# A change to a kernel

A Trainium2 kernel in Tile. Each change is traced through the code before it is run; then its result is given, and at the end why.

## The inputs

From the reference program:

~~~python
D_MODEL = 1024
BATCH = 1
SEQ = 512
DEPTH = 2
N_MIXERS = 2
N_A_LAYERS = (DEPTH + 1) // 2
N_B_LAYERS = DEPTH // 2
HG_EXPAND = 128
HG_HEADS = D_MODEL // HG_EXPAND
HG_KDIM = HG_EXPAND
HG_VDIM = D_MODEL // HG_HEADS
HG_CHUNK = 32
ATT_HEAD_DIM = 128
ATT_HEADS = D_MODEL // ATT_HEAD_DIM
DILATED_GROUPS = ((128, 1), (512, 4), (2048, 16))
N_GROUPS = len(DILATED_GROUPS)
ATT_QKV_COLS = N_GROUPS * 3 * ATT_HEADS * ATT_HEAD_DIM
ROPE_THETA = 500000.0
ROPE_DIM = ATT_HEAD_DIM // 4
D_FF = -(-(8 * D_MODEL) // (3 * 256)) * 256
NORM_EPS = 1e-6
kernel_name = 'hybrid_hgrn2_dilated_attn_block'
_drawn_inputs = setup_inputs
def setup_inputs(seed: int = 0) -> dict:
    key = jax.random.key(seed)
    ks = jax.random.split(key, 16)
    D = D_MODEL
    nrm = jax.random.normal
    x = nrm(ks[0], (BATCH, SEQ, D), jnp.float32)
    c = nrm(ks[1], (BATCH, D), jnp.float32)
    offset = jax.random.randint(ks[2], (BATCH, 1), 0, 1024, dtype=jnp.int32)
    positions = offset + jnp.arange(SEQ, dtype=jnp.int32)[None, :]
    ada_w = nrm(ks[3], (DEPTH, D, 6 * D), jnp.float32) * (0.5 * D ** -0.5)
    ada_b = nrm(ks[4], (DEPTH, 6 * D), jnp.float32) * 0.02
    norm_g = 1.0 + 0.05 * nrm(ks[5], (DEPTH, 4, D), jnp.float32)
    hgrn_w_in = nrm(ks[6], (N_A_LAYERS, D, 4 * D), jnp.float32) * D ** -0.5
    hgrn_lower_bounds = 1.0 + 0.5 * nrm(ks[7], (N_A_LAYERS, D), jnp.float32)
    hgrn_norm_g = 1.0 + 0.05 * nrm(ks[8], (N_A_LAYERS, D), jnp.float32)
    hgrn_w_out = nrm(ks[9], (N_A_LAYERS, D, D), jnp.float32) * D ** -0.5
    attn_w_in = nrm(ks[10], (N_B_LAYERS, D, ATT_QKV_COLS), jnp.float32) * D ** -0.5
    attn_w_out = nrm(ks[11], (N_B_LAYERS, D, D), jnp.float32) * D ** -0.5
    ffn_w_in = nrm(ks[12], (DEPTH, D, 2 * D_FF), jnp.float32) * D ** -0.5
    ffn_w_out = nrm(ks[13], (DEPTH, D_FF, D), jnp.float32) * D_FF ** -0.5
    return {'x': x, 'c': c, 'positions': positions, 'ada_w': ada_w, 'ada_b': ada_b,
            'norm_g': norm_g, 'hgrn_w_in': hgrn_w_in, 'hgrn_lower_bounds': hgrn_lower_bounds,
            'hgrn_norm_g': hgrn_norm_g, 'hgrn_w_out': hgrn_w_out, 'attn_w_in': attn_w_in,
            'attn_w_out': attn_w_out, 'ffn_w_in': ffn_w_in, 'ffn_w_out': ffn_w_out}
def setup_inputs(seed=0):
    import zlib
    import numpy as np
    out = dict(_drawn_inputs(seed))
    spreads = {}
    factors = {}
    for name, (base, spread) in spreads.items():
        noise = np.random.default_rng([zlib.crc32(name.encode()), seed]).standard_normal(out[name].shape)
        drawn = base * np.exp(spread * noise) if base else spread * noise
        out[name] = jnp.asarray(drawn.astype(out[name].dtype))
    for name, factor in factors.items():
        out[name] = (out[name] * factor).astype(out[name].dtype)
    return out
~~~

## The kernel

This version passes the check below. Parts that the changes do not touch are left out, as marked.

~~~python
from contextlib import ExitStack
import heapq
import numpy as np
import concourse.bass as bass
import concourse.tile as tile
from concourse import mybir
from concourse.masks import make_identity
F32 = mybir.dt.float32
F32R = mybir.dt.float32r
I32 = mybir.dt.int32
AF = mybir.ActivationFunctionType
OP = mybir.AluOpType
P = 128
S = 512
D = 1024
KT = D // P
NT = S // P
DFF = 2816
NF = DFF // P
# ... lines 20 to 22 left out
ORDERED = {mybir.EngineType.PE, mybir.EngineType.Activation, mybir.EngineType.DVE, mybir.EngineType.Pool}
# ... lines 24 to 31 left out
class Stream:
    def __init__(self, nc, pool, items, raws, parts):
        self.nc, self.pool, self.items, self.raws, self.parts = nc, pool, items, raws, parts
        self.loaded = 0
        self.done = 0
        self.raw = {}
        self.ready = []
        self.wpos = [i for i, it in enumerate(items) if it[0] == "w"]
        self.taken = 0
# ... lines 41 to 45 left out
        t = self.pool.tile([P, 2048], F32, name=f"raw{i}", tag="raw", bufs=self.raws)
# ... lines 47 to 59 left out
        self.raw[i] = t
    def fill(self, most=99):
        real = lambda i: self.items[i][1] is not None
        while self.loaded < len(self.items) and sum(map(real, range(self.done, self.loaded))) + real(self.loaded) <= self.raws:
            if most == 0:
                return
            most -= 1
            self._load(self.loaded)
            self.loaded += 1
# ... lines 69 to 83 left out
    def pieces(self, n, flat=False):
        i = self.done
        t = self.raw.pop(i)
        hi, lo = self.places(i)
        self.ready.append((hi, lo))
        self.done += 1
        rows = 1 if flat else KT
        size = 2048 // rows // n
        cut = lambda a, k: a.rearrange("p (k c) -> p k c", k=rows)[:, :, k * size:(k + 1) * size]
        def pair(k):
            return (lambda: self.nc.scalar.copy(cut(hi, k), cut(t, k)),
                    lambda: self.nc.vector.tensor_sub(cut(lo, k), cut(t, k), cut(hi, k).bitcast(F32)))
        return [pair(k) for k in range(n)]
# ... lines 97 to 101 left out
    def places(self, i, first=0):
# ... lines 103 to 107 left out
    def take(self, ahead=None):
        ahead = self.parts - 1 if ahead is None else ahead
        k = min(self.taken + ahead, len(self.wpos) - 1)
        stop = next((i for i in range(self.done, len(self.items)) if self.items[i][0] in WHOLE), len(self.items))
        self.process_to(min(self.wpos[k] + 1, stop))
        if k == len(self.wpos) - 1:
            self.process_to(stop)
        self.taken += 1
        return self.ready.pop(0)
class Plan:
    LATE = {"PE": 0.55, "DMA": 0.3}
    def __init__(self):
        self.tasks, self.names, self.seq = [], {}, {}
    def add(self, eng, cost, fn=None, r=(), w=(), goal=None, late=None, urgent=False, other=None):
        t = dict(id=len(self.tasks), eng=eng, cost=cost, fn=fn, goal=goal, urgent=urgent, other=other,
                 late=self.LATE.get(eng, 0.08) if late is None else late, deps=set(), outs=[])
        for keys, writes in ((r, False), (w, True)):
            for key in keys:
                base, sub = key[:2], key[2:]
                n = self.names.setdefault(base, {"made": None, "subs": {}})
                if n["made"] is not None:
                    t["deps"].add(n["made"])
                s = n["subs"].setdefault(sub, [None, []])
                if s[0] is not None:
                    t["deps"].add(s[0])
                if writes:
                    t["deps"].update(s[1])
                    n["subs"][sub] = [t["id"], []]
                else:
                    s[1].append(t["id"])
        t["deps"].discard(t["id"])
        self.tasks.append(t)
        return t["id"]
    def place(self, tag, bufs, make):
        k = self.seq[tag] = self.seq.get(tag, -1) + 1
        base = (tag, k % bufs)
        n = self.names.setdefault(base, {"made": None, "subs": {}})
        t = self.add(None, 0.0, None, w=[("order", tag)])
        deps = self.tasks[t]["deps"]
        for last, readers in n["subs"].values():
            deps.update(readers + ([] if last is None else [last]))
        if n["made"] is not None:
            deps.add(n["made"])
        self.names[base] = {"made": t, "subs": {}}
        box = []
        self.tasks[t]["fn"] = lambda e: box.append(make())
        return Place(base, box)
    def run(self):
# ... lines 156 to 164 left out
        left = {t["id"]: len(t["deps"]) for t in ts}
        ready, free, wait, done, now = {}, {}, {}, [], 0.0
        events = []
        def finish(t, at):
            for o in t["outs"]:
                u = ts[o]
                late = 0.0 if u["eng"] == t["eng"] else t["late"]
# ... lines 172 to 176 left out
        def enter(t):
            wait.setdefault(t["eng"], []).append(t["id"])
            if t["other"]:
                wait.setdefault(t["other"][0], []).append(t["id"])
# ... lines 181 to 185 left out
        while events:
            now = heapq.heappop(events)
            moved = True
            while moved:
                moved = False
                for eng in list(wait):
                    able = [i for i in wait[eng] if ready[i] <= now + 1e-9]
# ... lines 193 to 195 left out
                    for i in able:
                        soon = [u for u in wait[eng] if now + 1e-9 < ready[u] < now + ts[i]["cost"] - 0.15 and ts[u]["urgent"]
# ... lines 198 to 203 left out
                    wait[t["eng"]].remove(i)
# ... lines 205 to 228 left out
class Fillers:
    def __init__(self):
        self.at = {}
        self.n = 0
    def add(self, when, fn):
        self.at.setdefault(max(when, self.n), []).append(fn)
    def tick(self):
        for fn in self.at.pop(self.n, []):
            fn()
        self.n += 1
# ... lines 239 to 241 left out
def block_kernel(tc, x, c, positions, ada_w, ada_b, norm_g, hgrn_w_in, lower, hgrn_norm_g, hgrn_w_out,
# ... lines 243 to 249 left out
    with ExitStack() as ctx:
        ctx.enter_context(tc.tile_pool(name="shift", bufs=1, side="right")).tile([P, 16], F32, name="shift_r")
# ... lines 252 to 255 left out
        uid = [0]
        def bank(tag):
            uid[0] += 1
            return psum.tile([P, 512], F32, name=f"ps_{tag}{uid[0]}", tag=tag, bufs={"mm": 4, "a": 2, "b": 2}[tag])
        def fresh(p, shape, tag, bufs=1, dt=F32):
            uid[0] += 1
            return p.tile(shape, dt, name=f"{tag}{uid[0]}", tag=tag, bufs=bufs)
# ... lines 263 to 291 left out
        gates = {}
# ... lines 293 to 373 left out
        def ada_seq(*vecs):
            res, last = [], None
            for l, v in vecs:
                for hf in range(2):
                    res.append([ada_item(l, v, hf, 0)])
                    res.append(([fin_item(*last)] if last else []) + [ada_item(l, v, hf, 1)])
                    last = (l, v, hf)
            return res + [[], [fin_item(*last)]]
# ... lines 382 to 389 left out
        def weave(ws, others, first, every=1):
            res, o, n = [], list(others), 0
            for i, w in enumerate(ws):
                res.append(w)
                while i >= first + n * every and o:
                    res += o.pop(0)
                    n += 1
            return res + [i for g in o for i in g]
        items = []
        W = hgrn_w_in[0]
        hg = []
        for p in range(4):
            hg += [win(W, D + p * 256), win(W, p * 256)]
            if p:
                hg.append(win(W, 3 * D + (p - 1) * 256))
        hg.append(win(W, 3 * D + 3 * 256))
        hg_o = [wtok(hgrn_w_out[0], kq, hf * 512) for hf in range(2) for kq in range(2)]
        PLAIN = (3, 2)
        def ffn_ws(l):
            a, w = [], ffn_w_in[l]
            for j in range(PLAIN[l]):
                a += [win(w, j * 256), win(w, DFF + j * 256)]
            for f in range(2 * PLAIN[l], NF):
# ... lines 413 to 423 stand in the diff
        AW = attn_w_in[0]
        def av(g, hf):
            return [wtok(AW, kq, (g * 3 + 2) * D + hf * 512) for kq in range(2)]
        by_seven = lambda g: g > 0
        def aqk(g, hd):
            w = [AW[:, (g * 3 + k) * D + hd * P:(g * 3 + k) * D + (hd + 1) * P].rearrange("(k p) n -> p k n", p=P) for k in range(2)]
            return ("quarters", (w[1], w[0])) if by_seven(g) else ("w", tuple(w))
        order, at = [], []
        def values(hf, gs):
            for g in gs:
                order.append(("v", g, hf))
                at.extend([("half", w[1]) for w in av(g, hf)])
        def pairs(hd, gs=range(3)):
            for g in gs:
                order.append(("qk", g, hd))
                at.append(aqk(g, hd))
        def woven(others, every):
            items.extend(weave(at, others, 0, every))
            at.clear()
        for hf in range(2):
            at += av(0, hf)
        pairs(0, (0, 1))
        values(0, (1, 2))
        woven([], 1)
        late = ada_seq((1, 2), (1, 3))
# ... lines 449 to 451 left out
        woven(late[:6], 2)
        values(1, (1, 2))
# ... lines 454 to 456 left out
        woven(late[6:], 2)
        items += [wtok(attn_w_out[0], kq, hf * 512) for hf in range(2) for kq in range(2)]
        f1a, f1b = ffn_ws(1)
        items += f1a + weave(f1b[:9], ada_seq((1, 5)), 0) + f1b[9:]
        st = Stream(nc, wp, items, 2, 3)
        fl = Fillers()
        uh = base.tile([P, KT, S], F32R, name="uh")
        ul = base.tile([P, KT, S], F32R, name="ul")
        def split(hi, lo, src):
            act.copy(hi, src)
            dve.tensor_sub(lo, src, hi.bitcast(F32))
        def three(ps, ah, al, bh, bl, start, stop, part=False):
            pe.matmul(ps, ah, bh, start=start, stop=False, skip_group_check=part)
            pe.matmul(ps, ah, bl, start=False, stop=False, skip_group_check=part)
            pe.matmul(ps, al, bh, start=False, stop=stop, skip_group_check=part)
        def block(whi, wlo, c0, width, ps=None, tok=slice(0, S), kts=range(KT), u=(uh, ul)):
            ps = bank("mm") if ps is None else ps
# ... lines 474 to 483 left out
        class Turn:
# ... lines 485 to 499 left out
            def gated(self, t, k):
                self.yg[t, k] = fresh(self.pl, [P, 512], "yg", 6)
                dve.tensor_mul(self.yg[t, k], self.y[k][t], self.gate[:, k * 512:(k + 1) * 512])
# ... lines 503 to 525 left out
            def flip(self, t, banks):
                self.b[t] = banks
                for kt in range(KT):
# ... lines 529 to 539 left out
                    else:
                        dve.tensor_scalar(u[:, k], src, A, B, op0=OP.mult, op1=OP.add)
            def hi_of(self, t, q):
                act.copy(uh[:, q * 4:q * 4 + 4, t * P:(t + 1) * P], self.u[t, q])
            def lo_of(self, t, q, sub):
                q4, tok = slice(q * 4, q * 4 + 4), slice(t * P, (t + 1) * P)
                sub.tensor_sub(ul[:, q4, tok], self.u[t, q], uh[:, q4, tok].bitcast(F32))
            def parts_of(self, t, q, sub=pool):
                self.hi_of(t, q)
# ... lines 549 to 571 stand in the diff
                three(y, oh[kt][:, tok], ol[kt][:, tok], w[0][:, c], w[1][:, c], kt == 0, kt == KT - 1)
            def mm(t, kts):
                if t not in y1:
# ... lines 575 to 622 stand in the diff
            n.sq_y(1, 0)
            n.gated(1, 0)
            n.sq_y(2, 0)
            n.upds(0)
            n.sq_y(3, 0)
            n.gated(2, 0)
            n.r_h(0)
            hi_a()
            n.xn(0)
            mm(1, range(8))
# ... lines 633 to 639 left out
            mm(2, range(4))
            n.flip(0, [bank("b"), bank("b")])
# ... lines 642 to 648 left out
            st.fill()
            mm(3, range(4))
            (hi_a, lo_a), (hi_b, lo_b) = st.pieces(2)
            mm(2, range(4, 6))
            n.flip(1, [bank("b"), bank("b")])
# ... lines 654 to 656 left out
            mm(2, range(6, 8))
# ... lines 658 to 666 left out
            mm(3, range(4, 8))
# ... lines 668 to 703 left out
            tok = slice(256, S)
# ... lines 705 to 742 left out
        def token_sums(th, tl, room, uh=uh, ul=ul):
# ... lines 744 to 751 left out
            def cut():
                for k in (3, 0, 2, 1):
                    act.copy(th[:, k], t[k])
                    dve.tensor_sub(tl[:, k], t[k], th[:, k].bitcast(F32))
            return cut
        def seven_products(fs, mid, seeded, spare, th, tl):
# ... lines 758 to 763 left out
            def shift():
# ... lines 765 to 872 left out
        def ffn(l, first, close, nxt, side):
            turns.close()
            close()
            with ExitStack() as fx:
# ... lines 877 to 880 left out
                with ExitStack() as qx:
# ... lines 882 to 887 left out
                    for j in range(PLAIN[l]):
# ... lines 889 to 898 left out
                        if j == 0:
                            cut = token_sums(th, tl, midt[:, NF - 8:])
# ... lines 901 to 907 left out
                roll = fx.enter_context(tc.tile_pool(name=f"roll{l}", bufs=1, side=bass.opposite_side(side)))
                y0 = [bank("mm") for _ in range(NT)]
                y1 = [bank("a"), bank("b"), bank("a"), bank("b")]
                parts = {}
                def part(f):
                    oh, ol = fresh(roll, [P, S], "oh", 5, F32R), fresh(roll, [P, S], "ol", 5, F32R)
# ... lines 914 to 918 left out
                def prods(t, f, w, k, halves=(0, 1)):
                    oh, ol = parts[f]
                    tok = slice(t * P, (t + 1) * P)
                    for n in halves:
                        a = slice(k * D + n * 512, k * D + (n + 1) * 512)
                        three((y0, y1)[n][t], oh[:, tok], ol[:, tok], w[0][:, a], w[1][:, a], f == 0, f == NF - 1)
                for j in range(NJ - 2):
                    if j == 2 and l == 0:
                        with tc.tile_pool(name="angles", bufs=1, side=bass.opposite_side(side)) as rp:
# ... lines 928 to 934 left out
                ws = [st.take(), st.take(1)]
# ... lines 936 to 939 left out
                def mm(t, ks=range(4)):
                    for k in ks:
                        prods(t, NF - 4 + k, ws[k // 2], k % 2)
# ... lines 943 to 1032 left out
        vp = hx.enter_context(tc.tile_pool(name="h_v", bufs=1))
        v_tok = vp.tile([P, NT, D], F32, name="v_tok")
        first, vraw, vhi, vlo = {}, {}, {}, {}
# ... lines 1036 to 1112 left out
        def u_hi(e, tok=slice(0, S)):
            act.activation(uh[:, e, tok], xnT[:, e, tok], AF.Identity, bias=cols[:, 0, e:e + 1], scale=cols[:, 1, e:e + 1])
        def u_lo(e, sub, tok=slice(0, S)):
# ... lines 1116 to 1129 left out
        def v_pass(e, which, hf, t):
            tok = slice(t * P, (t + 1) * P)
# ... lines 1132 to 1144 left out
        early, late = slice(0, 256), slice(256, S)
# ... lines 1146 to 1149 left out
        with tc.manual_schedule(engines=ORDERED):
# ... lines 1151 to 1274 left out
        otp = hx.enter_context(tc.tile_pool(name="h_ot", bufs=1))
        oT = heads_of(otp)
        cx = hx.enter_context(ExitStack())
# ... lines 1278 to 1285 left out
        def tok_proj(done):
            ws = [st.take(), st.take(1)]
            for t in range(NT):
                ps = bank("mm")
                tok = slice(t * P, (t + 1) * P)
# ... lines 1291 to 1388 left out
        def core_d(g):
            hd = g["hd"]
            tb = bank("a")
            for b in range(NT):
                pe.transpose(tb[:, b * P:(b + 1) * P], g["on"][:, b * P:(b + 1) * P], ident)
            act.activation(oT[hd], tb, AF.Copy, scale=hng[:, hd:hd + 1])
        def gate_pair(p):
            whi, wlo = st.take()
            for k in range(2):
                ps = block(whi, wlo, k * P, 256)
                sg = fresh(qp, [P, S], "Q", 2)
                act.activation(sg, ps, AF.Sigmoid)
                dve.tensor_mul(sg, sg, ps)
                fl.add(fl.n + (2 if p < 3 else 4),
                       lambda hd=2 * p + k, sg=sg: dve.tensor_mul(oT[hd], oT[hd], sg))
                fl.tick()
# ... lines 1405 to 1408 left out
        for p in range(4):
            tiles = []
            whi, wlo = st.take()
            for k in range(2):
                ps = block(whi, wlo, k * P, 256)
                T = fresh(sb, [P, S], "T", 3)
                K = fresh(sc, [P, S], "K", 2)
                act.activation(T, ps, AF.Sigmoid)
                act.activation(K, ps, AF.Sigmoid, scale=-1.0)
                tiles.append([T, K])
                fl.tick()
            whi, wlo = st.take()
            for k in range(2):
                ps = block(whi, wlo, k * P, 256)
                Q = fresh(qp, [P, S], "Q", 2)
                act.activation(Q, ps, AF.Sigmoid)
                dve.tensor_mul(Q, Q, ps)
                tiles[k].append(Q)
                if k == 1:
                    for i in range(2):
                        n = fl.n + i
                        g = {}
                        fl.add(n, lambda g=g, a=(2 * p + i, *tiles[i]): g.update(head_prep(*a)))
                        fl.add(n + LAG, lambda g=g: core_a(g))
                        fl.add(n + LAG + 1, lambda g=g: core_b(g))
                        fl.add(n + LAG + 2, lambda g=g: core_c(g))
                        fl.add(n + LAG + 3, lambda g=g: core_d(g))
                fl.tick()
            if p:
                gate_pair(p - 1)
# ... lines 1439 to 1445 stand in the diff
        scr = dpool.tile([NH, 2, S, 2], F32, name="scr")
        h_away = dpool.tile([NT, P, D], F32, name="h_away")
        back = lambda t: lambda: act.dma_start(h[:, t], h_away[t])
        heads = {}
        def open_attention():
            ctx.enter_context(hx)
            otp = hx.enter_context(tc.tile_pool(name="a_ot", bufs=1))
            oT.extend(heads_of(otp))
            store.append(otp)
            hx.enter_context(cx)
            vp = cx.enter_context(tc.tile_pool(name="a_v", bufs=1))
            V.extend(vp.tile([P, NT, 512], F32, name=f"V{g}") for g in range(3))
            banks = {}
            def v_prod(ws, t, kts):
                if t not in banks:
                    banks[t] = bank("mm")
                tok = slice(t * P, (t + 1) * P)
                for kt in kts:
                    w = slice((kt % 4) * 512, (kt % 4 + 1) * 512)
                    three(banks[t], uh[:, kt, tok], ul[:, kt, tok], ws[kt // 4][0][:, w], ws[kt // 4][1][:, w],
                          kt == 0, kt == KT - 1)
                if kts[-1] == KT - 1:
                    act.copy(V[0][:, t], banks[t])
            return v_prod
        ffn(0, first, h0.close, ((1, 0), open_attention), "right")
# ... lines 1471 to 1477 left out
        ap = cx.enter_context(tc.tile_pool(name="a_core", bufs=1))
        mkx = cx.enter_context(ExitStack())
        mk = mkx.enter_context(tc.tile_pool(name="a_short", bufs=1))
        maskN = mk.tile([P, 256], F32, name="maskN")
        maskR = mk.tile([P, 256], F32, name="maskR")
        upx = cx.enter_context(ExitStack())
        up = upx.enter_context(tc.tile_pool(name="a_u", bufs=1))
        up.tile([P, 96], F32, name="pad")
        apart = [up.tile([P, KT, S], F32R, name=f"apart{k}") for k in range(2)]
        for kt in range(KT):
# ... lines 1488 to 1530 left out
        def scores(hd, g):
# ... lines 1532 to 1542 left out
            if g == 0:
                PN, sN, nN = st_["PN"], st_["sN"], st_["nN"]
# ... lines 1545 to 1562 left out
            else:
                PR, mR = st_["PR"], st_["mR"]
# ... lines 1565 to 1597 left out
        def merge_r(hd):
            st_ = heads[hd]
            wR = weights_of(st_["sR"], st_["oR"])
            for r in range(NT):
                dve.tensor_scalar(st_["PR"][:, r], st_["PR"][:, r], wR[:, r:r + 1], None, op0=OP.mult)
        def merge_n(hd):
            st_ = heads[hd]
            wN = weights_of(st_["sN"], st_["oN"])
            for t in range(NT):
                lo = 0 if t else P
                dve.tensor_scalar(st_["PN"][:, t, lo:256], st_["PN"][:, t, lo:256], wN[:, t:t + 1], None, op0=OP.mult)
        def flip(src, ts, half):
# ... lines 1610 to 1613 left out
            pt = h[:, 3, flip_no[0] % 2 * 512:flip_no[0] % 2 * 512 + 512]
# ... lines 1615 to 1620 left out
        def flips_r(hd):
            st_ = heads[hd]
            st_["p1"] = flip(st_["PR"], range(4), 0)
            st_["p2"] = flip(st_["PR"], range(4), 1)
        def flips_n(hd):
            st_ = heads[hd]
            st_["p0"] = flip(st_["PN"], range(1, 4), 0)
            st_["pn"] = flip(st_["PN"], range(4), 1)
        def pv_r(hd):
            st_ = heads[hd]
            hs = slice((hd % 4) * P, (hd % 4 + 1) * P)
            b = bank("b")
            for r in range(NT):
                sl = slice(r * P, (r + 1) * P)
                pe.matmul(b[:, sl], V[1][:, r, hs], st_["p1"][:, sl], start=True, stop=False)
                pe.matmul(b[:, sl], V[2][:, r, hs], st_["p2"][:, sl], start=False, stop=True)
            act.copy(L4(oT[hd]), V4(b))
        def pv_n(hd):
            st_ = heads.pop(hd)
            hs = slice((hd % 4) * P, (hd % 4 + 1) * P)
            b = bank("b")
            for t in range(NT):
                sl = slice(t * P, (t + 1) * P)
                pe.matmul(b[:, sl], V[0][:, t, hs], st_["pn"][:, sl], start=True, stop=t == 0)
                if t:
                    pe.matmul(b[:, sl], V[0][:, t - 1, hs], st_["p0"][:, sl], start=False, stop=True)
            dve.tensor_add(oT[hd], oT[hd], b)
        plan = Plan()
        ticks, clock = Fillers(), [0.0]
        at_item, places_of = [st.done], {}
        ready_first = list(range(len(st.ready)))
# ... lines 1652 to 1656 left out
        mm_of = lambda tag="mm": plan.place(tag, 4 if tag == "mm" else 2, lambda: bank(tag))
        slot = lambda tag, bufs, shape, pl: plan.place(tag, bufs, lambda: fresh(pl, shape, tag, bufs))
        def PE(cost, fn, r=(), w=()):
            plan.add("PE", cost, lambda e: fn(), r, w, goal=clock[0])
            clock[0] += cost
        def ACT(cost, fn, r=(), w=(), **k):
            plan.add("ACT", cost, lambda e: fn(), r, w, **k)
        def DVE(cost, fn, r=(), w=(), **k):
            plan.add("DVE", cost, lambda e: fn(), r, w, **k)
        def POOL(cost, fn, r=(), w=(), **k):
            plan.add("POOL", cost, lambda e: fn(), r, w, **k)
        def COPY(fn, r=(), w=()):
            plan.add("SP", 0.1, lambda e: fn(), r, w, late=2.4)
        def load_next():
            def make():
                while st.items[st.loaded][1] is None:
                    st.raw[st.loaded] = None
                    st.loaded += 1
                st._load(st.loaded)
                st.loaded += 1
                return st.raw[st.loaded - 1]
            p = plan.place("raw", 2, make)
            plan.add("DMA", 3.4, None, w=[p()], late=2.2)
            queue.append(p)
        queue = []
        for i in range(st.done, st.loaded):
            if st.items[i][1] is not None:
                queue.append(plan.place("raw", 2, lambda i=i: st.raw[i]))
        def done_with_raw():
            load_next()
        acc_of = {}
        def condition(item):
            kind, src, _, (l, v, hf, *kq) = item
            if kind == "ada":
                raw = queue.pop(0)
                if kq[0] == 0:
                    acc_of[l, v, hf] = plan.place("acc", 2, acc_place)
                a = acc_of[l, v, hf]
                for k in range(4):
                    def chunk(k=k):
                        r, sc = V4(raw.t)[:, k], cond[:, kq[0] * 4 + k:kq[0] * 4 + k + 1]
                        if kq[0] * 4 + k == 0:
                            dve.tensor_scalar(a.t, r, sc, None, op0=OP.mult)
                        else:
                            dve.scalar_tensor_tensor(a.t, r, sc, a.t, op0=OP.mult, op1=OP.add)
                    DVE(0.68, chunk, [raw()], [a()])
                if kq[0] == 1:
                    POOL(3.3, lambda: pool.partition_all_reduce(a.t, a.t, P, bass.bass_isa.ReduceOp.add), w=[a()])
                done_with_raw()
                return
            a = acc_of.pop((l, v, hf))
            if kind == "do":
                col = ("col", (l, v, hf))
                for k in range(4):
                    c = l * 4 + v - (1 if v > 2 else 0)
                    DVE(0.36, lambda k=k: to_col(cols[:, c, hf * 4 + k:hf * 4 + k + 1], a.t, k), [a()], [col + (k,)])
                DVE(0.3, lambda: col_done(l, v, slice(hf * 4, hf * 4 + 4)), [col + (k,) for k in range(4)])
                return
            raw = queue.pop(0)
            if hf == 0:
                gates[l, v] = plan.place("gate", 1, lambda: fresh(base, [P, D], "gate", 1))
            place = gates[l, v]
            half_of = lambda: place.t[:, hf * 512:(hf + 1) * 512]
            DVE(0.65, lambda: dve.tensor_add(half_of(), a.t, raw.t[:, 0:512]), [a(), raw()], [place(hf)])
            DVE(0.7, lambda: dve.scalar_tensor_tensor(half_of(), half_of(), 1.0, raw.t[:, 512:D], op0=OP.add, op1=OP.mult),
                [raw()], [place(hf)])
            done_with_raw()
        def next_weights():
            while True:
                item = st.items[at_item[0]]
                at_item[0] += 1
                if item[0] in ("w", "quarters", "half"):
                    return queue.pop(0)
                condition(item)
        def split_place(first):
            return plan.place("hl", 3, lambda: st.part_tiles(first))
        def products(cost, dst, key, terms, begin, reads):
            def go():
                todo = [p for t in terms() for p in t]
                for i, (x, y) in enumerate(todo):
                    pe.matmul(dst(), x, y, start=begin and i == 0, stop=i == len(todo) - 1, skip_group_check=True)
            PE(cost, go, reads, [key])
        triple = lambda xh, xl, yh, yl: ((xh, yh), (xh, yl), (xl, yh))
        a_of = lambda r, c: [[a[:, r * 4 + k, c * 256:c * 256 + 256] for a in apart] for k in range(4)]
        t_of = lambda i: [[a[:, i, k] for a in (th, tl)] for k in range(4)]
        t1, T3, T4, t2 = (t_of(i) for i in range(4))
        def turned(g, rows, q, k, last=False):
            rot = slot("rot", 1, [P, 256], mk)
            DVE(0.37, lambda: dve.stream_shuffle(rot.t, rows.t, [(i + 16) % 32 for i in range(32)]), [rows(i) for i in range(4)], [rot()])
            DVE(0.36, lambda: dve.tensor_mul(rot.t, rot.t, cs[:, 1]), w=[rot()])
            DVE(0.36, lambda: dve.tensor_mul(rows.t, rows.t, cs[:, 0]), w=[rows(i) for i in range(4)])
            DVE(0.36, lambda: dve.tensor_add(rows.t, rows.t, rot.t), [rot()], [rows(i) for i in range(4)])
            if g and not last:
# ... lines 1750 to 1764 left out
        def new_rows():
# ... lines 1766 to 1769 left out
            return plan.place("rows", 2, make)
        def sevens(g, hd):
            s_ = {}
            def cut(part, k):
                raw, p = s_["raw"], s_["p1"]
                ACT(0.58, lambda: act.copy(Q(p.t[0], part), Q(raw.t, k)), [raw(k)], [p("h", part)])
                DVE(0.62, lambda: dve.tensor_sub(Q(p.t[1], part), Q(raw.t, k), Q(p.t[0], part).bitcast(F32)), [raw(k), p("h", part)], [p("l", part)])
            def add(to, k):
                raw = s_["raw"]
                DVE(0.62, lambda: dve.tensor_add(Q(raw.t, to), Q(raw.t, to), Q(raw.t, k)), [raw(k)], [raw(to)])
            def prepare_1():
                s_["raw"] = r = next_weights()
                plan.add(None, 0.0, None, [r()], [r(k) for k in range(4)])
                s_["p1"] = split_place(R0)
                cut(0, 1)
                add(1, 0)
                cut(1, 1)
                add(0, 2)
                add(1, 2)
                cut(2, 1)
                add(1, 3)
            def prepare_2():
                raw = s_["raw"]
                s_["p2"] = p = split_place(R0)
                for n in (1, 0):
                    two = slice(n * 1024, n * 1024 + 1024)
                    keys = [2 * n, 2 * n + 1]
# ... lines 1797 to 1816 left out
            def products_2():
                first, both, u2, u4 = s_["b"]
# ... lines 1819 to 1826 left out
                def keys(n, src, b):
# ... lines 1828 to 1841 left out
        def plain(g, hd):
            s_ = {}
            def prepare():
# ... lines 1845 to 1850 left out
                for n in range(2):
                    two = slice(n * 1024, n * 1024 + 1024)
# ... lines 1853 to 1882 left out
        def value_unit(i, hf):
# ... lines 1884 to 1889 left out
            def cut(tile, o, k, c):
                p, raw = ps[tile], raws[k]
                ACT(1.0, lambda: act.copy(G(p.t[0], o), C(raw.t, c)), [raw(c)], [p("h", o)])
                DVE(1.15, lambda: dve.tensor_sub(G(p.t[1], o), C(raw.t, c), G(p.t[0], o).bitcast(F32)), [raw(c), p("h", o)], [p("l", o)])
            def add(to, one, two):
                (a, ca), (b, cb), (d, cd) = to, one, two
                DVE(1.15, lambda: dve.tensor_add(C(raws[a].t, ca), C(raws[b].t, cb), C(raws[d].t, cd)),
                       [raws[b](cb), raws[d](cd)], [raws[a](ca)])
# ... lines 1898 to 1954 left out
        def scores_of(hd, g):
            st_ = heads[hd]
            q, k = st_.pop(("q", g)), st_.pop(("k", g))
            qk = [q(0), q(1), k(0), k(1)]
            if g == 0:
                PN, pn = PNs[hd % 2], ("PN", hd % 2)
                st_["PN"] = PN
                sN, nN = st_["sN"], st_["nN"] = slot("sN", 2, [P, NT, 2], ap), slot("nN", 2, [P, NT], ap)
                for t2 in range(2):
                    b = mm_of("a")
                    def go(t2=t2, b=b):
                        for t in (2 * t2, 2 * t2 + 1):
                            o, f = (t % 2) * 256, 0 if t else P
                            pe.matmul(b.t[:, o + f:o + 256], q.t[:, t * P:(t + 1) * P], k.t[:, (t - 1) * P + f:(t + 1) * P],
                                      start=True, stop=True)
# ... lines 1970 to 1986 left out
            PR, mR, sR, nR = st_["PR"], st_["mR"], st_["sR"], st_["nR"]
            b = mm_of("a")
            def go():
                for r in range(NT):
                    sl = slice(r * P, (r + 1) * P)
                    pe.matmul(b.t[:, sl], q.t[:, sl], k.t[:, sl], start=True, stop=True)
# ... lines 1993 to 2023 left out
        def merged(hd):
# ... lines 2025 to 2031 left out
            for t in range(NT):
                o = 0 if t else P
                ACT(0.42, lambda t=t, o=o: act.activation(st_["PN"][:, t, o:256], st_["PN"][:, t, o:256], AF.Copy, scale=f.t[:, 0, t:t + 1]),
                    [f(0)], [("PN", hd % 2, t)])
        def flipped(hd, name, which, ts, hf):
            st_ = heads[hd]
            src = st_[which]
            b = mm_of("a")
            reads = [("PR", 0, hf + 1, t) for t in ts] if which == "PR" else [("PN", hd % 2, t) for t in ts]
            def go():
                for t in ts:
                    pe.transpose(b.t[:, t * P:(t + 1) * P], src[:, t, hf * P:(hf + 1) * P], ident)
            PE(0.114 * len(ts), go, reads, [b()])
# ... lines 2045 to 2047 left out
            pt = plan.place("pt", 2, make)
            o = ts[0] * P
            ACT(0.6, lambda: act.copy(pt.t[:, o:], b.t[:, o:]), [b()], [pt()])
            st_[name] = pt
        whole_v = lambda g: [("V", g, n) for n in "XYZU"]
        def sums_r(hd):
            st_ = heads[hd]
            hs = slice((hd % 4) * P, (hd % 4 + 1) * P)
            b, p1, p2 = mm_of("b"), st_["p1"], st_["p2"]
            def go():
                for r in range(NT):
                    sl = slice(r * P, (r + 1) * P)
                    pe.matmul(b.t[:, sl], V[1][:, r, hs], p1.t[:, sl], start=True, stop=False)
                    pe.matmul(b.t[:, sl], V[2][:, r, hs], p2.t[:, sl], start=False, stop=True)
            PE(1.8, go, [p1(), p2()] + whole_v(1) + whole_v(2), [b()])
            ACT(1.05, lambda: act.copy(L4(oT[hd]), V4(b.t)), [b()], [("oT", hd)])
        def sums_n(hd):
            st_ = heads[hd]
            hs = slice((hd % 4) * P, (hd % 4 + 1) * P)
            b, p0, pn = mm_of("b"), st_["p0"], st_["pn"]
            def go():
                for t in range(NT):
                    sl = slice(t * P, (t + 1) * P)
                    pe.matmul(b.t[:, sl], V[0][:, t, hs], pn.t[:, sl], start=True, stop=t == 0)
                    if t:
                        pe.matmul(b.t[:, sl], V[0][:, t - 1, hs], p0.t[:, sl], start=False, stop=True)
            PE(1.6, go, [p0(), pn(), ("V", 0)], [b()])
            DVE(0.63, lambda: dve.tensor_add(oT[hd], oT[hd], b.t), [b()], [("oT", hd)])
            if hd == 3:
                plan.add("SP", 0.1, lambda e: act.dma_start(V[0], v_away), [], [("V", 0)], late=6.0)
        def begin_head(i):
            heads[i] = {}
            n = ticks.n
            ticks.add(n + 3, lambda: scores_of(i, 0))
            ticks.add(n + 5, lambda: scores_of(i, 1))
            ticks.add(n + 7, lambda: scores_of(i, 2))
            ticks.add(n + 9, lambda: merged(i))
            ticks.add(n + 10, lambda: [flipped(i, f"p{k + 1}", "PR", range(4), k) for k in range(2)])
# ... lines 2086 to 2092 stand in the diff
            else:
                two = sevens(g, i) if by_seven(g) else plain(g, i)
                steps += [("qk", g, i, k, *p) for k, p in enumerate(two)]
        ahead = 0
        for n, (kind, g, hd, k, prepare, go) in enumerate(steps):
            while ahead < min(len(steps), n + 3):
                steps[ahead][4]()
                ahead += 1
            if kind == "qk" and g == 0:
                begin_head(hd)
            if kind == "v" and (n == 0 or steps[n - 1][0] != "v"):
                for fn in ticks.at.pop(ticks.n, []):
                    fn()
# ... lines 2106 to 2136 stand in the diff
TC_ARGS = dict(schedule_with_timeline_sim=True)
_OUTS = [((1, S, D), 'float32')]
def _inv_freq():
    f = (500000.0 ** (-np.arange(0, 32, 2, dtype=np.float64) / 32)).astype(np.float32)
    return np.tile(f, 8).reshape(P, 1)
def kernel(**inputs):
    import concourse.bacc as bacc
    from concourse.bass_utils import run_bass_kernel_spmd
    nc = bacc.Bacc("TRN2", target_bir_lowering=False, num_devices=1, dynamic_dma_scratch_size=2048)
# ... lines 2146 to 2150 left out
    for name, a in arrays.items():
        args.append(nc.dram_tensor(name, a.shape, mybir.dt.from_np(a.dtype), kind="ExternalInput").ap())
    for i, (shape, dtype) in enumerate(_OUTS):
        args.append(nc.dram_tensor(f"out_{i}_dram", shape, mybir.dt.from_np(np.dtype(dtype)), kind="ExternalOutput").ap())
# ... lines 2155 to 2158 left out
~~~

## The check

Each version is built for the chip and then run in the instruction-level simulator with its race detector on. The run must end, and the outputs must be finite and agree with the reference within bounds. A version can fail by a data race, a semaphore race, a deadlock, NaN or inf, wrong values, a read of memory that it has not written, or a refusal by the build. The simulator fills memory that was never written with NaN and refuses most reads of bytes that still belong to an earlier tile. Tile gives a tile its slot at its first write; tiles of one tag take their slots in the order in which the code first writes them, while other ready work may be reordered; a deadlock over slots is found when the kernel is built. The race detector takes semaphore waits and drains, with what follows from them, as order. Queue order serves between TensorE's matmuls and transposes, except in the row-tile case below; on another engine it does not order a compute instruction's write after an earlier compute instruction's read, whatever the distance. It also counts as data races, when nothing orders them, two engines on one PSUM bank and 32-partition quadrant, reads included; two matmuls from different row tiles of one tiling mode into one bank and quadrant; and two Pool instructions in which different Q7 cores both read or both write the same 16 partitions, the cores being counted from each operand's start partition. A wait on an engine's compute instruction covers its earlier compute instructions. Most reads of SBUF or PSUM bytes last written under another tensor's name are refused, padding included.

## Change 1, to the kernel above

~~~diff
--- before.py
+++ after.py
@@ -413,11 +413,12 @@
                 a.append(("quarters", tuple(w[:, c:c + P].rearrange("(k p) n -> p k n", p=P) for c in (DFF + f * P, f * P))))
             return a, [wrow(ffn_w_out[l], j) for j in range(NF // 2)]
         gate_loads, gate_fins = ada_halves(0, 5)
-        items += weave(hg, ada_seq((0, 2), (0, 4), (0, 3)), 1)
-        items += weave(hg_o, [g for g in ada_seq((1, 4)) if g], 0, 0.5)
+        shift = ada_seq((1, 4))
+        items += weave(hg, ada_seq((0, 2), (0, 4), (0, 3)), 1) + shift[0]
+        items += weave(hg_o, shift[1:4], 0)
         f0a, f0b = ffn_ws(0)
         n0 = 2 * PLAIN[0]
-        items += weave(f0a[:n0], gate_loads[:2] + [gate_fins[:1]], 2) + f0a[n0:]
+        items += weave(f0a[:n0], shift[5:] + gate_loads[:2] + [gate_fins[:1]], 2) + f0a[n0:]
         gate = gate_loads[2:]
         rest = ada_seq((1, 1), (1, 0))
         items += weave(f0b, gate + [gate_fins[1:] + rest[0]] + rest[1:], 0, 0.8)
@@ -549,23 +550,21 @@
                 self.lo_of(t, q, sub)
         def heads_of(otp):
             return [fresh(otp, [P, S], *(("oT", 7) if hd < 6 else ("oT_late", 2))) for hd in range(NH)]
-        def mixer_out(oT, otp, groups, gate, l, side, close, tail=None):
-            aux = ExitStack()
-            oh, ol = [], []
-            def parts(n):
-                uid[0] += 1
-                pp = aux.enter_context(tc.tile_pool(name=f"parts{uid[0]}", bufs=1, side=bass.opposite_side(side)))
-                place = not oh
-                for _ in range(n):
-                    oh.append(fresh(pp, [P, S], f"oh{len(oh)}", 1, F32R))
-                if place:
-                    pp.tile([P, 72], F32, name=f"pad{uid[0]}")
-            def cut(kt):
-                ol.append(fresh(otp, [P, S], *(("oT", 7) if kt < 7 else ("oT_late", 2)), F32R))
-                split(oh[kt], ol[kt], oT[kt])
-            parts(groups[0])
-            y0 = [bank("mm") for _ in range(NT)]
-            y1 = {}
+        def out_parts(aux, oh, n, side):
+            uid[0] += 1
+            pp = aux.enter_context(tc.tile_pool(name=f"parts{uid[0]}", bufs=1, side=bass.opposite_side(side)))
+            place = not oh
+            for _ in range(n):
+                oh.append(fresh(pp, [P, S], f"oh{len(oh)}", 1, F32R))
+            if place:
+                pp.tile([P, 72], F32, name=f"pad{uid[0]}")
+        low_place = lambda otp, kt: fresh(otp, [P, S], *(("oT", 7) if kt < 7 else ("oT_late", 2)), F32R)
+        def mixer_out(oT, otp, gate, l, side, close, made=None):
+            if made is None:
+                aux, oh, ol, y0, y1 = ExitStack(), [], [], [bank("mm") for _ in range(NT)], {}
+                out_parts(aux, oh, KT, side)
+            else:
+                aux, oh, ol, y0, y1, ws = made
             def prods(y, t, kt, w):
                 tok = slice(t * P, (t + 1) * P)
                 c = slice((kt % 4) * 512, (kt % 4 + 1) * 512)
@@ -575,48 +574,22 @@
                     y1[t] = bank("a")
                 for kt in kts:
                     prods(y1[t], t, kt, ws[kt // 4])
-            if tail is None:
+            if made is None:
                 for kt in range(KT):
                     if kt % 4 == 0:
                         w = st.take()
-                    cut(kt)
+                    ol.append(low_place(otp, kt))
+                    split(oh[kt], ol[kt], oT[kt])
                     for t in range(NT):
                         prods(y0[t], t, kt, w)
                 ws = [st.take(1), st.take(0)]
-            else:
-                with tc.manual_schedule(engines=ORDERED):
-                    for kt in range(3):
-                        cut(kt)
-                    for kt in range(KT):
-                        if kt % 4 == 0:
-                            w = st.take(0)
-                        if kt == KT - 1:
-                            ws = [st.take(0), st.take(0)]
-                            mm(0, range(7))
-                        for t in range(NT):
-                            prods(y0[t], t, kt, w)
-                        if kt == 0:
-                            for fn in tail[-1]:
-                                fn()
-                            parts(groups[1])
-                        if kt < 4:
-                            cut(kt + 3)
-                        for fn in tail.get(kt, ()):
-                            fn()
-                        if kt == 6:
-                            cut(7)
-                        if kt in (4, 5):
-                            for hi_f, lo_f in st.pieces(2, True):
-                                hi_f()
-                                lo_f()
-                            st.fill()
             close()
             n = Turn(side, y0, y1, gate, (l, 1))
             fixed.enter_context(tc.manual_schedule(engines=ORDERED))
             (hi_a, lo_a), (hi_b, lo_b) = st.pieces(2)
             n.sq_y(0, 0)
             n.gated(0, 0)
-            mm(0, range(8) if tail is None else (7,))
+            mm(0, range(8) if made is None else (7,))
             n.sq_y(0, 1)
             n.gated(0, 1)
             n.r_y(0)
@@ -1439,7 +1412,7 @@
         gate_pair(3)
         cx.close()
         tcx.close()
-        first = mixer_out(oT, otp, (8,), gates.pop((0, 2)), 0, "left", lambda: None)
+        first = mixer_out(oT, otp, gates.pop((0, 2)), 0, "left", lambda: None)
         h0 = hx
         hx, cx = ExitStack(), ExitStack()
         oT, V, store = [], [], []
@@ -2086,7 +2059,7 @@
             ticks.add(n + 11, lambda: sums_r(i))
             ticks.add(n + 11, lambda: [flipped(i, "p0", "PN", range(1, 4), 0), flipped(i, "pn", "PN", range(4), 1)])
             ticks.add(n + 12, lambda: sums_n(i))
-        steps, after = [], []
+        steps = []
         for kind, g, i in order:
             if kind == "v":
                 steps += [("v", None, None, k, *p) for k, p in enumerate(value_unit(g - 1, i))]
@@ -2106,31 +2079,69 @@
             go()
             if kind == "qk" and by_seven(g):
                 ticks.tick()
-        for _ in range(2):
+        used = [t["id"] for t in plan.tasks if t["eng"] == "PE"]
+        aux, oh, ol, y1 = ExitStack(), [], [], {}
+        rows_of, ws, opened = [], [], ("opened", 0)
+        def out_weights():
             raw, p = next_weights(), plan.place("hl", 3, lambda: st.part_tiles(0))
             for n in range(2):
                 two = slice(n * 1024, n * 1024 + 1024)
-                ACT(1.0, lambda raw=raw, p=p, two=two: act.copy(p.t[0][:, two], raw.t[:, two]), [raw()], [p("h", n)], goal=clock[0])
-                DVE(1.15, lambda raw=raw, p=p, two=two: dve.tensor_sub(p.t[1][:, two], raw.t[:, two], p.t[0][:, two].bitcast(F32)),
-                    [raw(), p("h", n)], [p("l", n)], goal=clock[0])
+                ACT(1.0, lambda: act.copy(p.t[0][:, two], raw.t[:, two]), [raw()], [p("h", n)])
+                DVE(1.15, lambda: dve.tensor_sub(p.t[1][:, two], raw.t[:, two], p.t[0][:, two].bitcast(F32)), [raw(), p("h", n)], [p("l", n)])
             done_with_raw()
-            after.append(p)
+            ws.append(p)
+        def open_parts(n, after, close):
+            t = plan.add(None, 0.0, lambda e: (close(), out_parts(aux, oh, n, "left")), [], [opened + (len(rows_of),)])
+            plan.tasks[t]["deps"].update(after)
+            rows_of.extend([opened + (len(rows_of),)] * n)
+        def out_cut(kt):
+            ACT(0.58, lambda: act.copy(oh[kt], oT[kt]), [("oT", kt), rows_of[kt]], [("oh", kt)])
+            def low():
+                ol.append(low_place(store[0], kt))
+                dve.tensor_sub(ol[kt], oT[kt], oh[kt].bitcast(F32))
+            DVE(0.62, low, [("oT", kt), ("oh", kt)], [("ol", kt), ("lows", 0)])
+        def out_prods(b, t, kt, w):
+            tok, c = slice(t * P, (t + 1) * P), slice((kt % 4) * 512, (kt % 4 + 1) * 512)
+            def go():
+                three(b.t, oh[kt][:, tok], ol[kt][:, tok], w.t[0][:, c], w.t[1][:, c], kt == 0, kt == KT - 1)
+            PE(0.68, go, [("oh", kt), ("ol", kt)] + [w(a, kt % 4 // 2) for a in "hl"], [b()])
+        def come_back(t, keys):
+            plan.add("ACT", 0.1, lambda e: back(t)(), [], keys, late=6.0)
+        out_weights()
+        out_weights()
+        open_parts(3, used, upx.close)
+        for kt in range(3):
+            out_cut(kt)
+        y0 = [mm_of() for _ in range(NT)]
+        last = ticks.n
+        for kt in range(KT):
+            if kt == 7:
+                y1[0] = mm_of("a")
+                for k in range(7):
+                    out_prods(y1[0], 0, k, ws[2 + k // 4])
+            for t in range(NT):
+                out_prods(y0[t], t, kt, ws[kt // 4])
+            for _ in range({0: 3, 2: 1, 4: 1, 5: 1, 6: 1}.get(kt, 0)):
+                ticks.tick()
+            if kt == 0:
+                open_parts(5, [t["id"] for t in plan.tasks if t["eng"] == "PE"], mkx.close)
+                come_back(0, [("PN", 0, t) for t in range(NT)])
+            if kt < 4:
+                out_cut(kt + 3)
+            if kt == 5:
+                come_back(2, [("PR", 0, g, r) for g in (1, 2) for r in range(NT)])
+                come_back(1, [("PN", 1, t) for t in range(NT)])
+            if kt == 6:
+                assert not ticks.at
+                come_back(3, [plan.place("pt", 2, lambda: None)() for _ in range(2)])
+                out_cut(7)
+            if kt in (4, 5):
+                out_weights()
         with tc.manual_schedule(engines=ORDERED | {mybir.EngineType.SP}):
             planned = plan.run()
-        st.ready += [tuple(p.t) for p in after]
-        st.done, st.taken = at_item[0], st.taken + sum(k == "qk" and not by_seven(g) for k, g, _ in order)
-        for st_ in heads.values():
-            for name, p in st_.items():
-                if isinstance(p, Place):
-                    st_[name] = p.t
-        for name, p in gates.items():
-            if isinstance(p, Place):
-                gates[name] = p.t
-        upx.close()
-        tail = {-1: [lambda: pv_n(6), lambda: scores(7, 2), mkx.close], 2: [lambda: merge_r(7), back(0)], 3: [lambda: merge_n(7)],
-                4: [lambda: flips_r(7)], 5: [lambda: pv_r(7), lambda: flips_n(7), back(2)], 6: [lambda: pv_n(7), back(1)],
-                7: [back(3)]}
-        first = mixer_out(oT, store[0], (3, 5), gates.pop((1, 2)), 1, "left", cx.close, tail)
+        st.done, st.taken = at_item[0], st.taken + 4 + sum(k == "qk" and not by_seven(g) for k, g, _ in order)
+        made = aux, oh, ol, [b.t for b in y0], {0: y1[0].t}, [p.t for p in ws[2:]]
+        first = mixer_out(oT, store[0], gates.pop((1, 2)).t, 1, "left", cx.close, made)
         ffn(1, first, hx.close, None, "right")
 _INS = ['x', 'c', 'positions', 'ada_w', 'ada_b', 'norm_g', 'hgrn_w_in', 'hgrn_lower_bounds', 'hgrn_norm_g',
         'hgrn_w_out', 'attn_w_in', 'attn_w_out', 'ffn_w_in', 'ffn_w_out']
~~~

### Trace

1. The hunks, in order.
- Items: the `(1, 4)` vector becomes `shift`, spread over the tail of `hg`, `hg_o` and `f0a`. It touches tag raw and the accumulators.
- `mixer_out`: `parts` and `cut` become `out_parts` and `low_place`, and `tail` becomes `made`. It touches oh, ol, y0, y1 and ws.
- The layer 0 call drops `(8,)`.
- `steps, after = [], []` becomes `steps = []`.
- The end of attention: the hand-ordered tail becomes plan tasks. These are `out_weights` (tag hl, 3 slots), `open_parts` (closes a_u and a_short, opens oh pools), `out_cut`, `out_prods` (four mm banks, one a bank), `come_back` (DMAs into `h`), seven ticks, and the hand-over `made`.

2. Items. `ada_seq((1, 4))` gives six groups: load hf0 kq0; load hf0 kq1; load hf1 kq0; finish hf0 with load hf1 kq1; an empty one; finish hf1. `shift[0]`, `shift[1:4]` and `shift[5:]` skip only the empty group 4.
- `weave(hg_o, shift[1:4], 0)` gives w0, g1, w1, g2, w2, g3, w3, so the item after w3 is still `f0a[0]`, which `st.pieces(2)` expects.
- `weave(f0a[:6], ..., 2)` places the finish after f0a[2], then gate0, gate1 and the first gate finish after f0a[5]. `take` processes up to `stop`, so an item before the next WHOLE one is still handled.
- At most two accumulators are alive: hf1 of `(1, 4)` finishes before gate0. Closed.

3. `mixer_out`, layer 0. With `made is None`, `out_parts(aux, oh, KT, side)` opens eight oh rows with the pad, as `parts((8,))` did. `ol.append(low_place(otp, kt))` followed by `split` is the old `cut`. The banks in `y0` get their slots only at first write, so creating them earlier changes nothing. `ws` is bound in both branches before `mm` runs. Closed.

4. Tick count. The old tail began with `pv_n(6)` and `scores(7, 2)`, so `ticks.n` ends at the tick of `sums_n(6)`, with `scores_of(7, 2)` one later if each (g, hd) of `sevens` has two steps. That return is left out. Then +6 to +12 of head 7 are seven ticks, and `{0: 3, 2: 1, 4: 1, 5: 1, 6: 1}` sums to seven. On that reading `assert not ticks.at` holds.

5. `come_back`. Do the DMAs overwrite live data? `come_back(0)` writes keys `("PN", 0, t)`, whose last reader is head 6's flip, already added. `come_back(2)` and `come_back(1)` follow the kt 5 tick that adds head 7's PN flips, and the PR flips came at kt 4. `come_back(3)` takes two new `pt` places after `sums_n(7)`. `Plan.add` puts previous readers into the dependencies on a write. Closed.

6. Low halves. ol[0] takes the seventh slot of oT; ol[kt] for kt 1 to 6 takes the slot of oT[kt - 1]; ol[7] takes that of oT[6]. The key `("lows", 0)` is written by each `low`, so allocations run in kt order, and each oT[kt - 1] was read by the previous cut. Closed.

7. `open_parts(3, used, upx.close)`. `used` holds every PE task so far, so the products that read `apart` precede the close. The second, `mkx.close`, waits on PE tasks only. a_short holds `maskN`, `maskR` and the tag rot. Is a mask still needed by a DVE or other task after the score matmul of (7, 2)? No printed key ties such a task to the close. The lines of `scores_of` after that matmul are left out, so this stays an open risk, not a finding.

8. `out_weights`. The loop reads:
`for n in range(2):`
`two = slice(n * 1024, n * 1024 + 1024)`
`ACT(1.0, lambda: act.copy(p.t[0][:, two], raw.t[:, two]), ...)`
The removed form bound the slice: `lambda raw=raw, p=p, two=two:`. Does the new lambda run while `two` is still its own slice? `ACT` calls `plan.add("ACT", cost, lambda e: fn(), ...)`, which only stores it; it runs inside `plan.run()`. By then `out_weights` has returned with `two = slice(1024, 2048)`. `raw` and `p` are fixed per call, but `two` is one cell shared by all four lambdas of a call.
- n = 0: the task keyed `p("h", 0)` writes columns 1024 to 2047 of p.t[0].
- n = 1: the task keyed `p("h", 1)` writes columns 1024 to 2047 again.
- Both DVE subtractions likewise write p.t[1] only in columns 1024 to 2047.
Columns 0 to 1023 of both tiles are never written, for all four weights.

9. Who reads them? `out_prods` at kt 0 uses `c = slice(0, 512)`, at kt 1 `slice(512, 1024)`, and passes `w.t[0][:, c]` and `w.t[1][:, c]` to `three`. Its declared reads are `w("h", 0)` and `w("l", 0)`, satisfied by tasks that wrote the wrong columns, so the plan lets the matmul go. kt 2 and 3 read 1024 to 2047, which are good; kt 4 and 5 read the unwritten half of the second weight.

10. What lies in those bytes? Each `part_tiles` place is one of three hl slots, and the splits during attention used those slots before. The bytes therefore belong to an earlier tile, last written under another name. The simulator refuses such a read before any value is compared. Could another line fill them? Only these ACT and DVE tasks write p.t, since `next_weights` returns the raw. Nothing closes the suspicion.

11. Other closures. `out_cut` and `out_prods` take kt, t and w as parameters, so each call has its own cell. `open_parts` binds n and close the same way. The first `open_parts` adds key ("opened", 0, 0) and the second ("opened", 0, 3); both are read through `rows_of[kt]`. These are sound.

12. Hand-over. `y1 = {0: tile}` has products 0 to 6; `mm(0, (7,))` adds the last with `ws[1]` and stop set. The late binding spoils that weight too, but the kt 0 matmul comes earlier.

13. Weighing. The late-bound `two` is certain on every schedule: the first output-projection matmul, kt 0 on columns 0 to 511 of the split weight, reads bytes that this tile never received. The close of a_short could be met earlier, at the build, but rests on lines left out. The forecast is a refused read of another tile's bytes.

Verdict before the run: it reads memory that it has not written, or goes out of bounds (chance of passing: 3 in 100).

### Result

The version read memory that it had not written, or went out of bounds.

~~~text
RuntimeError: Attempt to read data for sbuf tensor hiq59_10845 (id: 1008) accessed memory that's potentially conflicting with
  - hiq44_9585 (line 103, 
~~~

## Trying a fix

Steps 8 to 10 found it: hiq59_10845 (id 1008) is likely a high tile of `out_weights`, and hiq44_9585 the earlier tile in its bytes; the message is cut after "line 103,". Each lambda must bind its own `two`; the other printed deferred slices are already bound.

~~~diff
--- before.py
+++ after.py
@@ -2087,6 +2087,6 @@
             for n in range(2):
                 two = slice(n * 1024, n * 1024 + 1024)
-                ACT(1.0, lambda: act.copy(p.t[0][:, two], raw.t[:, two]), [raw()], [p("h", n)])
-                DVE(1.15, lambda: dve.tensor_sub(p.t[1][:, two], raw.t[:, two], p.t[0][:, two].bitcast(F32)), [raw(), p("h", n)], [p("l", n)])
+                ACT(1.0, lambda two=two: act.copy(p.t[0][:, two], raw.t[:, two]), [raw()], [p("h", n)])
+                DVE(1.15, lambda two=two: dve.tensor_sub(p.t[1][:, two], raw.t[:, two], p.t[0][:, two].bitcast(F32)), [raw(), p("h", n)], [p("l", n)])
             done_with_raw()
             ws.append(p)
~~~

With `two` bound when each lambda is made, n = 0 writes columns 0 to 1023 and n = 1 writes 1024 to 2047 of both split tiles, as the keys promise. No tile, slot or plan dependency is added. The close of a_short, which waits on PE tasks only, could still hide a second fault. The build and the simulator got past the close of the pools up to the refused read, so a pass is likely. Chance of passing: 85 in 100.

The patched version passed the check.

The run confirms the cure: with `two` bound in both tasks, the refused read is gone and the check passes, though the patched version was not run on a chip. It adds no order and gives up no part of the change. The forecast says the simulator "got past the close of the pools"; only the build is shown to have passed both closes, since `open_parts(5, ...)` waits for the kt 0 products, where by the code the read was refused.

## Why change 1 failed

The rule that decides the case is Python's: a lambda looks up a free variable when it runs, and `plan.add` only stores it until `plan.run()`. The removed loop was protected by `two=two` among its defaults. Moving the body into `out_weights` made `raw` and `p` local to each call, but not `two` to each pass of the loop. A chip would be harmed, by the code: half of each output-projection weight would be an earlier tile's bytes, giving wrong sums (not run).

The trace in hindsight. The trace's forecast was right. Step 8 decided it by asking when `two` is looked up, and step 9 matched the unwritten columns with the products that read them. Recounted: six groups in `ada_seq`, seven ticks, four `out_weights` calls, eight rows from 3 + 5.

Read as placing gate0 and gate1 after f0a[5], step 2 is wrong: `weave` puts them after f0a[3] and f0a[4], and only the first gate finish after f0a[5]; its limit of two accumulators stands. Step 4 rested on the unseen step count of `sevens`, step 7 on left-out lines of `scores_of`, and step 10 on the unseen `part_tiles`; the message supports step 10. The patched version passed with `mkx.close` as the change has it, so step 7's doubt showed no fault in the schedule that was run. Whether a dependency guarantees that order still rests on left-out lines.

To carry over. When loop code is moved into tasks that run later, check that each stored lambda keeps its own value of every name it uses that a later pass assigns again, and compare the columns actually written with those its dependency key claims.
